# A change to a kernel

A Trainium2 kernel in Tile for eight cores. Each change is traced through the code before it is run; then its result is given, and at the end why.

## The inputs

From the reference program:

~~~python
D_MODEL = 1024
BATCH = 1
SEQ = 1024
DEPTH = 2
MEM_LEN = 256
EPS = 1e-6
Q_BLOCK = 128
A_HEADS = 8
A_QK_DIM = 64
A_V_DIM = 2 * A_QK_DIM
A_WIDTH = A_HEADS * A_V_DIM
B_WIDTH = D_MODEL // 2
CONV_W = 3
C_HEADS = 12
C_DIM = 128
C_WIDTH = C_HEADS * C_DIM
X_HEADS = 4
X_DIM = 128
X_WIDTH = X_HEADS * X_DIM
EVEN_MIX = A_WIDTH + B_WIDTH + X_WIDTH
ODD_MIX = C_WIDTH + X_WIDTH
EVEN_IN = 4 * A_WIDTH + 4 * B_WIDTH + 2 * X_WIDTH
ODD_IN = 4 * C_WIDTH + C_HEADS + 2 * X_WIDTH
kernel_name = "hybrid_diffattn_shortconv_fox_memxattn"
_drawn_inputs = setup_float32
def setup_float32(seed: int = 0) -> dict:
    key = jax.random.key(0)
    ks = jax.random.split(key, 32)
    it = iter(range(32))
    ne = (DEPTH + 1) // 2
    no = DEPTH // 2
    def nrm(shape, scale):
        return scale * jax.random.normal(ks[next(it)], shape, jnp.float32)
    def gain(shape):
        return 1.0 + 0.02 * jax.random.normal(ks[next(it)], shape, jnp.float32)
    return {
        "x": nrm((BATCH, SEQ, D_MODEL), 1.0),
        "mem": nrm((BATCH, MEM_LEN, D_MODEL), 1.0),
        "e_norm_g": gain((ne, D_MODEL)),
        "e_w_in": nrm((ne, D_MODEL, EVEN_IN), D_MODEL ** -0.5),
        "e_w_out": nrm((ne, EVEN_MIX, D_MODEL), EVEN_MIX ** -0.5),
        "e_a_q_norm_g": gain((ne, A_QK_DIM)),
        "e_a_k_norm_g": gain((ne, A_QK_DIM)),
        "e_a_lambda": nrm((ne, 4, A_QK_DIM), 0.1),
        "e_a_out_norm_g": gain((ne, A_V_DIM)),
        "e_b_conv_w": nrm((ne, CONV_W, B_WIDTH), CONV_W ** -0.5),
        "e_b_conv_b": nrm((ne, B_WIDTH), 0.02),
        "e_x_q_norm_g": gain((ne, X_DIM)),
        "e_x_k_norm_g": gain((ne, X_DIM)),
        "e_mem_norm_g": gain((ne, D_MODEL)),
        "e_w_mem_kv": nrm((ne, D_MODEL, 2 * X_WIDTH), D_MODEL ** -0.5),
        "o_norm_g": gain((no, D_MODEL)),
        "o_w_in": nrm((no, D_MODEL, ODD_IN), D_MODEL ** -0.5),
        "o_w_out": nrm((no, ODD_MIX, D_MODEL), ODD_MIX ** -0.5),
        "o_c_q_norm_g": gain((no, C_DIM)),
        "o_c_k_norm_g": gain((no, C_DIM)),
        "o_c_forget_b": 3.0 + nrm((no, C_HEADS), 0.5),
        "o_x_q_norm_g": gain((no, X_DIM)),
        "o_x_k_norm_g": gain((no, X_DIM)),
        "o_mem_norm_g": gain((no, D_MODEL)),
        "o_w_mem_kv": nrm((no, D_MODEL, 2 * X_WIDTH), D_MODEL ** -0.5),
    }
def setup_float32(seed=0):
    import zlib
    import numpy as np
    out = dict(_drawn_inputs(seed))
    spreads = {}
    factors = {'e_norm_g': 3.353,
     'e_a_q_norm_g': 8.0,
     'e_a_k_norm_g': 8.0,
     'e_a_out_norm_g': 8.0,
     'e_b_conv_b': 8.0,
     'e_x_q_norm_g': 8.0,
     'e_x_k_norm_g': 8.0,
     'e_mem_norm_g': 8.0,
     'o_norm_g': 8.0,
     'o_c_q_norm_g': 8.0,
     'o_c_k_norm_g': 8.0,
     'o_x_q_norm_g': 8.0,
     'o_x_k_norm_g': 8.0,
     'o_mem_norm_g': 8.0}
    for name, (base, spread) in spreads.items():
        noise = np.random.default_rng([zlib.crc32(name.encode()), seed]).standard_normal(out[name].shape)
        drawn = base * np.exp(spread * noise) if base else spread * noise
        out[name] = __import__('jax').numpy.asarray(drawn.astype(out[name].dtype))
    for name, factor in factors.items():
        out[name] = (out[name] * factor).astype(out[name].dtype)
    return out
def setup_inputs():
    return {k: jnp.asarray(v).astype(jnp.bfloat16) for k, v in setup_float32(0).items()}
~~~

## The kernel

This version passes the check below. Parts that the changes do not touch are left out, as marked.

~~~python
import contextlib
import math
import concourse.bass as bass
from concourse import mybir
F32 = mybir.dt.float32
F16 = mybir.dt.float16
BF16 = mybir.dt.bfloat16
ALU = mybir.AluOpType
ACT = mybir.ActivationFunctionType
AX = mybir.AxisListType
GROUPS = [list(range(8))]
EPS = 1e-6
BIG = 1.0e30
def bc(ap, axis, n):
    a = ap.unsqueeze(axis)
    shape = list(a.shape)
    shape[axis] = n
# ... lines 18 to 24 stand in the diff
        while tasks and tasks[0][0] <= tick:
            active.append(tasks.pop(0)[1])
# ... lines 27 to 37 stand in the diff
        active = alive
        tick += 1
def kernel(tc, ins, outs):
    nc = tc.nc
    out = outs[0]
    pid_s = nc.sync.partition_id()
    pid_v = nc.vector.partition_id()
    pid_p = nc.tensor.partition_id()
    par_v, pair_v = pid_v % 2, pid_v // 2
    par_s, pair_s = pid_s % 2, pid_s // 2
    par_p = pid_p % 2
    v, s, g, pe = nc.vector, nc.scalar, nc.gpsimd, nc.tensor
    x, mem = ins["x"], ins["mem"]
    with contextlib.ExitStack() as st:
        cp = st.enter_context(tc.sbuf_pool(name="cp", bufs=1))
# ... lines 53 to 63 stand in the diff
            return pT.tile([128, 1024 if dt != F32 else 512], dt, name="tps")
        def colload(dst, src, off, k0=0, k1=8):
            nc.sync.dma_start(out=dst, in_=src[128 * k0:128 * k1, bass.ds(off, 128)].rearrange("(k p) c -> p k c", p=128))
        xt, memt = [None] * 8, [None] * 2
        W0c = wp.tile([128, 8, 1024], F16, name="W0c", tag="W0c")
        W0 = W0c[:, :, 0:512]
        Wc = W0c[:, :, 512:1024].rearrange("p k (b c) -> p k b c", b=4)
        Wx = wp.tile([128, 8, 256], F16, name="Wx", tag="Wx")
        Wm = [wp.tile([128, 8, 256], F16, name="Wm0", tag="Wm"), None]
        WO0 = wp.tile([128, 16, 1024], BF16, name="WO0", tag="WO")
        xs = wp.tile([128, 1024], BF16, name="xs")
        XT = wp.tile([128, 6, 1024], BF16, name="XT", tag="W1")
        W1_ = [None]
        n_x = [0]
        W1s = wp.tile([128, 8, 512], BF16, name="W1s")
        Wf = wp.tile([128, 8, 12], BF16, name="Wf")
        wi0, wi1 = ins["e_w_in"][0], ins["o_w_in"][0]
# ... lines 81 to 83 left out
        def loadx(t):
            xt[t] = xtile(f"xt{t}")
            nc.sync.dma_start(out=xt[t], in_=x[0, 128 * t:128 * (t + 1), :])
        prow = cp.tile([64, 128], BF16, name="prow")
        prows = {}
        def row(name, src, r, n=1):
# ... lines 90 to 105 left out
        small.append(lambda: nc.sync.dma_start(out=prow[40:43, :], in_=ins["e_b_conv_w"][0][:, bass.ds(pair_s * 128, 128)]))
        small.append(lambda: nc.sync.dma_start(out=prow[43:44, :], in_=ins["e_b_conv_b"][0:1, bass.ds(pair_s * 128, 128)]))
        gout = cp.tile([128, 128], BF16, name="gout")
        lamr = cp.tile([128, 256], BF16, name="lamr")
        fb = cp.tile([128, 12], BF16, name="fb")
        small.append(lambda: nc.sync.dma_start(out=gout[:], in_=ins["e_a_out_norm_g"][0].partition_broadcast(128)))
        small.append(lambda: nc.sync.dma_start(out=lamr[:], in_=ins["e_a_lambda"][0].rearrange("a d -> (a d)").partition_broadcast(128)))
        small.append(lambda: nc.sync.dma_start(out=fb[:], in_=ins["o_c_forget_b"][0].partition_broadcast(128)))
        def some(n):
            for _ in range(n):
                if small:
                    small.pop(0)()
        v.memset(prow[:], 0.0)
# ... lines 119 to 127 stand in the diff
        for t in range(2):
            memt[t] = xtile(f"memt{t}")
            nc.sync.dma_start(out=memt[t], in_=mem[0, 128 * t:128 * (t + 1), :])
            some(3)
        loadx(3)
        for b in range(2):
            colload(Wm[0][:, :, 128 * b:128 * (b + 1)].bitcast(BF16), ins["e_w_mem_kv"][0], pair_s * 128 + 512 * b)
        some(99)
        def loader():
            loadx(4)
            for b in range(2):
                colload(Wx[:, :, 128 * b:128 * (b + 1)].bitcast(BF16), wi0, pair_s * 128 + 6144 + 512 * b)
# ... lines 140 to 142 left out
            for b in (1, 0, 2, 3):
                colload(Wc[:, :, b, :].bitcast(BF16), wi0, pair_s * 128 + 4096 + 512 * b)
# ... lines 145 to 161 left out
        def load_W1(src):
            nc_off = [hA, hA + 1536, hB + 1536, hA + 3072, hB + 3072, hA + 4608]
            W1 = W1_[0] = wp.tile([128, 8, 768], BF16, name="W1", tag="W1")
            gate(Wf[0:1, 0, 0:1], src)
            nc.sync.dma_start(out=Wf[:], in_=wi1[:, 6144:6156].rearrange("(k p) c -> p k c", p=128))
            for i, off in enumerate(nc_off):
                gate(W1[0:1, 0, 128 * i:128 * i + 1], src)
                colload(W1[:, :, 128 * i:128 * (i + 1)], wi1, off)
        def load_W1s(src):
            for i, off in enumerate([hB, pair_s * 128 + 6156, hB + 4608, pair_s * 128 + 6668]):
                gate(W1s[0:1, 0, 128 * i:128 * i + 1], src)
                colload(W1s[:, :, 128 * i:128 * (i + 1)], wi1, off)
            Wm[1] = wp.tile([128, 8, 256], F16, name="Wm1", tag="Wm")
            for b in range(2):
                d = Wm[1][:, :, 128 * b:128 * (b + 1)].bitcast(BF16)
                gate(d[0:1, 0, 0:1], src)
                colload(d, ins["o_w_mem_kv"][0], pair_s * 128 + 512 * b)
        ones16 = cp.tile([128, 128], F16, name="ones16")
        g.memset(ones16[:], 1.0)
        id16 = cp.tile([128, 128], F16, name="id16")
        g.affine_select(out=id16[:], in_=ones16[:], compare_op=ALU.is_equal, fill=0.0, base=0,
                        pattern=[[-1, 128]], channel_multiplier=1)
        idb = cp.tile([128, 128], BF16, name="idb")
        g.tensor_copy(out=idb[:], in_=id16[:])
        nhalf = cp.tile([128, 8], F32, name="nhalf")
        g.memset(nhalf[:], -0.5)
        def rstd(dst, src, n):
# ... lines 189 to 207 stand in the diff
        cmask = cp.tile([128, 128], BF16, name="cmask")
        g.affine_select(out=cmask[:], in_=zb[:, 0:128], compare_op=ALU.is_ge, fill=BIG, base=0,
                        pattern=[[-1, 128]], channel_multiplier=1)
        sl8 = cp.tile([128, 8], F32, name="sl8")
        for h in range(8):
            v.memset(sl8[:, h:h + 1], 2.0 ** (-(h + 1)))
        slope = cp.tile([128, 1], F32, name="slope")
        v.tensor_copy(out=slope[:], in_=sl8[:, bass.ds(pid_v, 1)])
        AL = wp.tile([128, 1024], F32, name="AL", tag="AL")
        g.iota(AL[:], pattern=[[1, 1024]], base=0, channel_multiplier=0, allow_small_or_imprecise_dtypes=True)
        v.tensor_scalar(out=AL[:], in0=AL[:], scalar1=slope[:], scalar2=-1.0, op0=ALU.mult, op1=ALU.mult)
# ... lines 219 to 223 left out
        P = {}
        pcol = cp.tile([128, 64], F32, name="pcol")
        ge, gme, gmo, go = (pcol[:, 8 * i_:8 * i_ + 8] for i_ in range(4))
        def pcols(a, b):
            tp = tps(BF16)
            if a == 0:
                pe.transpose(tp[:, 0:8], grow[:], idb[0:8, 0:8])
            else:
                pe.transpose(tp[:, 0:64], prow[:], idb[0:64, 0:64])
            v.tensor_copy(out=pcol[:, a:b], in_=tp[:, a:b])
# ... lines 234 to 240 left out
        def params1():
# ... lines 242 to 251 left out
            nlam = cp.tile([128, 1], F32, name="nlam")
# ... lines 253 to 255 left out
        def params2():
            P["gX0"] = prod("gX0", "exq", "exk", 128 ** -0.5)
            P["gC1"] = prod("gC1", "ocq", "ock", -(128 ** -0.5))
            P["gX1"] = prod("gX1", "oxq", "oxk", 128 ** -0.5)
            P["cwf"], P["cbf"] = pcol[:, 40:43], pcol[:, 43:44]
            xsT = wp.tile([128, 8, 128], BF16, name="xsT")
            P["xsT"] = xsT
        def resid():
            tp = tps(BF16)
            for k in range(8):
                pe.transpose(tp[:, 128 * k:128 * (k + 1)], xs[:, 128 * k:128 * (k + 1)], idb[:])
            v.tensor_copy(out=P["xsT"][:], in_=tp[:].rearrange("p (k q) -> p k q", k=8))
        def consts1():
            smask2 = cp.tile([128, 2, 256], BF16, name="smask2")
# ... lines 270 to 272 left out
            smask = cp.tile([128, 256], BF16, name="smask")
            v.tensor_copy(out=smask[:], in_=smask2[:, bass.ds(par_v, 1), :].rearrange("p a b -> p (a b)"))
            onesb = cp.tile([128, 8], BF16, name="onesb")
            g.memset(onesb[:], 1.0)
            idf = cp.tile([64, 64], F32, name="idf")
            g.tensor_copy(out=idf[:], in_=id16[0:64, 0:64])
            P["onesb"], P["idf"] = onesb, idf
            onesf = cp.tile([128, 128], F32, name="onesf")
            g.memset(onesf[:], 1.0)
            tri = cp.tile([128, 128], F32, name="tri")
# ... lines 283 to 310 stand in the diff
            for t in range(2):
# ... lines 312 to 323 stand in the diff
            yield
            tp = tps()
            for t in range(2):
                pe.transpose(tp[:, 128 * t:128 * (t + 1)], kn[:, t, :], id16[:])
            v.tensor_copy(out=mkT[l][:], in_=tp[:, 0:256])
        def silu2(src, n, name, bufs=2, scale=0.5):
# ... lines 330 to 336 stand in the diff
            l = w3.tile([128, 1], F32, name="l" + name)
            s.activation(out=Pt[:, 0:n], in_=ps, func=ACT.Exp, bias=nm[:], scale=sign, accum_out=l[:])
            rl = w3.tile([128, 1], F32, name="rl" + name)
            v.reciprocal(out=rl[:], in_=l[:])
            return Pt, rl
        def rowmax(ps, name):
            nm = w3.tile([128, 1], F32, name="nm" + name)
            v.tensor_reduce(out=nm[:], in_=ps, axis=AX.X, op=ALU.max, negate=True)
            return nm
        def biasmax(ps, bias, name):
            nm = w3.tile([128, 1], F32, name="nm" + name)
            v.tensor_tensor_reduce(out=ps, in0=ps, in1=bias, scale=1.0, scalar=3.0e38, op0=ALU.add, op1=ALU.min, accum_out=nm[:])
            return nm
        def head_norm(src, a, d, name):
            qsq = w2.tile([128, a, d], F32, name="qsq" + name, tag="qsq", bufs=1)
            s.activation(out=qsq[:], in_=src, func=ACT.Square)
            qss = w3.tile([128, a], F32, name="qss" + name)
            v.tensor_reduce(out=qss[:], in_=qsq[:], axis=AX.X, op=ALU.add)
            rstd(qss[:], qss[:], d)
            return qss
        def pv_finish(Pt, rl, nblk, vfn, gz, dst, on_act):
            tp = tps()
# ... lines 359 to 363 left out
            else:
                v.tensor_copy(out=PT[:, 0:128 * nblk], in_=tp[:, 0:128 * nblk])
            yield
            o = tps(F32)
            for kb in range(nblk):
                pe.matmul(o[:, 0:128], lhsT=PT[:, 128 * kb:128 * (kb + 1)], rhs=vfn(kb), start=(kb == 0), stop=(kb == nblk - 1))
            y = w3.tile([128, 128], F16, name="y")
            v.scalar_tensor_tensor(out=y[:], in0=o[:, 0:128], scalar=rl[:], in1=gz, op0=ALU.mult, op1=ALU.mult)
            yield
            y_out(y, dst)
        def y_out(y, dst):
            tp2 = tps()
            pe.transpose(tp2[:, 0:128], y[:], id16[:])
            v.tensor_copy(out=dst, in_=tp2[:, 0:128].rearrange("p (c r) -> p c r", c=4))
        ys = [[wp.tile([128, 8, 128], F16, name=f"ys{l}{h}", tag=f"ys{h}") for h in range(2)] for l in range(2)]
        h1 = [wp.tile([128, 8, 64], F32, name=f"h1{h}") for h in range(2)]
        def xattn(l, i, qT, gz):
            ps = prj()
            pe.matmul(ps[:, 0:256], lhsT=qT, rhs=mkT[l][:], start=True, stop=True)
            nm = rowmax(ps[:, 0:256], "x")
            Pt, rl = exp_rows(ps[:, 0:256], 256, nm, "x", 256, sign=1.0)
            yield
            a = i % 2
# ... lines 387 to 408 stand in the diff
            for k in range(8):
                pe.matmul(ps[:], lhsT=uT[h][:, k, c0:c0 + 128], rhs=W0[:, k, :], start=(k == 0), stop=(k == 7))
# ... lines 411 to 417 stand in the diff
            gz = w3.tile([128, 128], F32, name="gzd", bufs=4)
            g.tensor_tensor(out=gz[:], in0=z[:], in1=P["goutf"][:], op=ALU.mult)
            yield
            qn = w2.tile([128, 4, 64], F16, name="qn")
            v.tensor_tensor(out=qn[:], in0=qk, in1=bc(qss[:], 2, 64), op=ALU.mult)
            yield
            tp = tps()
            qf = qn[:].rearrange("p a d -> p (a d)")
            for b in range(2):
                pe.transpose(tp[:, 128 * b:128 * (b + 1)], qf[:, 128 * b:128 * (b + 1)], id16[:])
            Qs = [Q0[j][t % 3] for j in range(2)]
            v.tensor_copy(out=K0[:, 128 * t:128 * (t + 1)], in_=tp[:, 128:256])
            for j in range(2):
                r0 = 64 * j
                v.tensor_scalar(out=Qs[j][r0:r0 + 64, :], in0=tp[r0:r0 + 64, 0:128], scalar1=P["gA0"][r0:r0 + 64, :], scalar2=None, op0=ALU.mult)
            yield
# ... lines 434 to 440 stand in the diff
                pe.matmul(S[:, 128 * t:n], lhsT=idb[:], rhs=cmask[:], start=False, stop=True)
                nm = biasmax(S[:, 0:n], AL[:, 0:n], f"d{j}")
                Ps.append(exp_rows(S[:, 0:n], n, nm, f"d{j}", 1024))
# ... lines 444 to 450 stand in the diff
            AT = w2.tile([128, 1024], F16, name="PT", bufs=2)
            for q0 in range(0, t + 1, 4):
                q1 = min(t + 1, q0 + 4)
                ap = tps(F32)
                for kb in range(q0, q1):
                    for j in range(2):
                        pe.matmul(ap[:, 128 * (kb - q0):128 * (kb - q0 + 1)], lhsT=Ps[j][0][:, 128 * kb:128 * (kb + 1)], rhs=D[j][:],
                                  start=(j == 0), stop=(j == 1))
                s.copy(out=AT[:, 128 * q0:128 * q1], in_=ap[:, 0:128 * (q1 - q0)])
            yield
            o = prj()
            for kb in range(t + 1):
                pe.matmul(o[:, 0:128], lhsT=AT[:, 128 * kb:128 * (kb + 1)], rhs=QKVZ[kb][:, 256:384], start=(kb == 0), stop=(kb == t))
            jk = w2.tile([128, 1024], BF16, name="osq", tag="junk", bufs=1)
            oss = w3.tile([128, 1], F32, name="oss")
            s.activation(out=jk[:, 0:128], in_=o[:, 0:128], func=ACT.Square, accum_out=oss[:])
            og = w3.tile([128, 128], F32, name="og", bufs=2)
            v.tensor_tensor(out=og[:], in0=o[:, 0:128], in1=gz[:], op=ALU.mult)
# ... lines 469 to 475 stand in the diff
        def x0(i):
            h, a = i // 2, i % 2
# ... lines 478 to 490 stand in the diff
            rstd(qss[:], qss[:], 128)
            z = silu2(A[:, 128:256], 128, "x")
            yield
            qn = w2.tile([128, 128], F16, name="xn")
            v.tensor_scalar(out=qn[:], in0=A[:, 0:128], scalar1=qss[:], scalar2=None, op0=ALU.mult)
            yield
            tp = tps()
            pe.transpose(tp[:, 0:128], qn[:], id16[:])
            xqT = w2.tile([128, 128], F16, name="xqT")
            s.activation(out=xqT[:], in_=tp[:, 0:128], func=ACT.Copy, scale=P["gX0"][:])
            yield
            yield from xattn(0, i, xqT[:], z[:])
# ... lines 503 to 509 stand in the diff
                ps = prj()
                for a in range(2):
                    for k in range(8):
# ... lines 513 to 536 stand in the diff
            with tc.collective(replica_groups=GROUPS, shared_outs=[dst], sems=1) as cc:
                (recv,) = cc.sems
                inc = cc.remote_dma_broadcast_einops(dst, src, remote_sem=recv, rearrange="R p S f -> S p R f")
                cc.wait_inc(recv, inc, acquire=[dst])
        def allg(src, dst, pat):
            with tc.collective(replica_groups=GROUPS, shared_outs=[dst], sems=1) as cc:
                (recv,) = cc.sems
                inc = cc.remote_dma_broadcast_einops(dst, src, remote_sem=recv, repeat=pat)
                cc.wait_inc(recv, inc, acquire=[dst])
# ... lines 546 to 549 left out
        def outproj(l, h, WO):
            rY = wp.tile([128, 8, 128], F16, name=f"rY{l}{h}", tag=f"rY{h}")
            a2a(ys[l][h][:], rY[:])
            P["rY"] = rY
# ... lines 554 to 556 left out
            ps = prj()
            for m in range(8):
                for i, (rh, row_) in enumerate(kts):
                    pe.matmul(ps[:, 64 * m:64 * m + 64], lhsT=WO[:, row_, 128 * m:128 * m + 128], rhs=rh,
                              start=(i == 0), stop=(i == 15))
                if m == 3:
# ... lines 563 to 569 stand in the diff
                if ps is None:
                    yield
            if h == 0:
                load_W1(P["rY"][0:1, 0, 0:1])
            hT = h1[h]
            p3 = ps[:].rearrange("p (k q) -> p k q", k=8)
            v.tensor_tensor(out=hT[:], in0=p3, in1=P["xsT"][:, :, 64 * h:64 * h + 64], op=ALU.add)
            sq = w2.tile([128, 8, 64], BF16, name="hsq", tag="hsq", bufs=1)
            s.activation(out=sq[:], in_=hT[:], func=ACT.Square)
            hg = w2.tile([128, 8, 64], F32, name="hg", tag="hg", bufs=1)
            v.tensor_tensor(out=hg[:], in0=hT[:], in1=bc(go, 2, 64), op=ALU.mult)
            yield
            pm = prj()
            for k in range(8):
                pe.matmul(pm[0:64, 0:1], lhsT=sq[:, k, :], rhs=P["onesb"][:, 0:1], start=(k == 0), stop=(k == 7))
            rs = w2.tile([64, 1], F32, name="rs")
            v.tensor_scalar(out=rs[:], in0=pm[0:64, 0:1], scalar1=1.0 / 1024, scalar2=EPS, op0=ALU.mult, op1=ALU.add)
            g.tensor_tensor(out=rs[:], in0=rs[:], in1=nhalf[0:64, 0:1], op=ALU.pow)
            yield
            rb = prj()
# ... lines 590 to 596 stand in the diff
        K1 = wp.tile([128, 2, 1024], F16, name="K1", tag="Wx")
        QKV1 = [None] * 8
        VZ1 = [wp.tile([128, 256], F16, name=f"vz{t}") for t in range(8)]
        Bc = [wp.tile([128, 1024], F32, name=f"Bc{j}", tag=("AL", "Bc1")[j]) for j in range(2)]
        lf = wp.tile([128, 8, 2], F32, name="lf")
        pre = wp.tile([128, 8, 2], F32, name="pre")
        def gates(h):
            if h == 0:
                load_W1s(uR[0][0:1, 0, 0, 0:1])
                Wf2 = cp.tile([128, 8, 2], F16, name="Wf2")
                fb2 = cp.tile([128, 2], F32, name="fb2")
                for j, c in ((0, pair_v * 3 + par_v * 2), (1, pair_v * 3 + 1)):
                    v.tensor_copy(out=Wf2[:, :, j], in_=Wf[:, :, bass.ds(c, 1)].rearrange("p k o -> p (k o)"))
                    v.tensor_copy(out=fb2[:, j:j + 1], in_=fb[:, bass.ds(c, 1)])
                P["Wf2"], P["fb2"] = Wf2, fb2
                v.memset(pre[:, 0, :], 0.0)
            else:
                WO1[0] = wp.tile([128, 16, 1024], BF16, name="WO1", tag="WO")
                for a in range(4):
                    gate(WO1[0][0:1, 4 * a, 0:1], uR[1][0:1, 0, 0, 0:1])
# ... lines 617 to 633 stand in the diff
            v.tensor_scalar(out=fm[:], in0=fx[:], scalar1=0.0, scalar2=None, op0=ALU.min)
            fa = w2.tile([128, 4, 2], F32, name="fa")
            v.scalar_tensor_tensor(out=fa[:], in0=fm[:], scalar=2.0, in1=fx[:], op0=ALU.mult, op1=ALU.subtract)
            s.activation(out=fa[:], in_=fa[:], func=ACT.Exp)
            s.activation(out=fa[:], in_=fa[:], func=ACT.Ln, bias=1.0)
            v.tensor_tensor(out=lf[:, 4 * h:4 * h + 4, :], in0=fm[:], in1=fa[:], op=ALU.subtract)
            for t in range(4 * h, min(7, 4 * h + 4)):
                v.tensor_tensor(out=pre[:, t + 1, :], in0=pre[:, t, :], in1=lf[:, t, :], op=ALU.add)
            yield
            pc = tps(F32)
            pe.matmul(pc[:, 0:8], lhsT=P["tri"][:], rhs=lf[:, 4 * h:4 * h + 4, :].rearrange("p a b -> p (a b)"), start=True, stop=False)
            pe.matmul(pc[:, 0:8], lhsT=P["onesf"][:], rhs=pre[:, 4 * h:4 * h + 4, :].rearrange("p a b -> p (a b)"), start=False, stop=True)
            cum = w2.tile([128, 8], F32, name="cum")
            v.tensor_copy(out=cum[:], in_=pc[:, 0:8])
            spl = w2.tile([128, 3, 8], BF16, name="spl")
            for i in range(3):
                v.tensor_copy(out=spl[:, i, :], in_=cum[:])
                if i < 2:
                    v.tensor_tensor(out=cum[:], in0=cum[:], in1=spl[:, i, :], op=ALU.subtract)
            yield
            for j in range(2):
                pb = tps(F32)
                for t in range(4):
                    for i in range(3):
                        pe.matmul(pb[:, 128 * t:128 * t + 128], lhsT=spl[:, i, 2 * t + j:2 * t + j + 1].broadcast_to([128, 128]),
                                  rhs=idb[:], start=(i == 0), stop=(i == 2))
                s.copy(out=Bc[j][:, 512 * h:512 * h + 512], in_=pb[:])
# ... lines 661 to 667 stand in the diff
            pe.matmul(S[:, mlo:n], lhsT=idb[:], rhs=mask, start=False, stop=True)
            nm = biasmax(S[:, 0:n], Bc[j][:, 0:n], f"d{j}")
            Pt, rl = exp_rows(S[:, 0:n], n, nm, f"d{j}", 1024)
# ... lines 671 to 683 stand in the diff
            qk = A[:, 0:384].rearrange("p (a d) -> p a d", a=3)
            qss = head_norm(qk, 3, 128, "1")
            gz = silu2(VZ1[t][:, 128:256], 128, "d", scale=1.0)
            yield
            qn = w2.tile([128, 3, 128], F16, name="qn1")
            v.tensor_tensor(out=qn[:], in0=qk, in1=bc(qss[:], 2, 128), op=ALU.mult)
            yield
            tp = tps()
            for b in range(3):
                pe.transpose(tp[:, 128 * b:128 * (b + 1)], qn[:, b, :], id16[:])
            qT = w2.tile([128, 128], F16, name="qT1")
            s.activation(out=qT[:], in_=tp[:, 0:128], func=ACT.Copy, scale=P["gC1"][:])
            v.tensor_copy(out=K1[:, :, 128 * t:128 * (t + 1)], in_=tp[:, 128:384].rearrange("p (j q) -> p j q", j=2))
            yield
            a, e = (t % 4) // 2, t % 2
            yield from fox(1, qT[:], 0, t + 1, cmask[:], 128 * t, lambda kb: QKV1[kb][:, 384:512], gz[:],
                           ys[1][h][:, 4 * a:4 * a + 4, 32 * e:32 * e + 32])
        def b1(i):
# ... lines 702 to 708 stand in the diff
            qss = head_norm(qk, 2, 128, "2")
            gz = silu2(A[:, 256:512], 256, "b", bufs=1)
            yield
            qn = w2.tile([128, 2, 128], F16, name="qn2")
            v.tensor_tensor(out=qn[:], in0=qk, in1=bc(qss[:], 2, 128), op=ALU.mult)
            yield
            tp = tps()
            for b in range(2):
                pe.transpose(tp[:, 128 * b:128 * (b + 1)], qn[:, b, :], id16[:])
            qT = w2.tile([128, 2, 128], F16, name="qT2")
            s.activation(out=qT[:, 0, :], in_=tp[:, 0:128], func=ACT.Copy, scale=P["gC1"][:])
            s.activation(out=qT[:, 1, :], in_=tp[:, 128:256], func=ACT.Copy, scale=P["gX1"][:])
            yield
            gb = fox(1, qT[:, 0, :], 1, 2 * i + 2, P["smask"][:], 256 * i, lambda kb: VZ1[kb][:, 0:128], gz[:, 0:128],
# ... lines 723 to 725 left out
            while live:
                for q in list(live):
                    try:
                        next(q)
# ... lines 730 to 733 left out
        def exch1(h):
            ps = None
            for ps in outproj(1, h, WO1[0]):
                if ps is None:
                    yield
            h2T = w2.tile([128, 8, 64], BF16, name="h2T", tag="hsq", bufs=1)
            v.tensor_tensor(out=h2T[:], in0=ps[:].rearrange("p (k q) -> p k q", k=8), in1=h1[h][:], op=ALU.add)
            yield
# ... lines 742 to 748 stand in the diff
            fin = wp.tile([64, 8, 1024], BF16, name=f"fin{h}", tag="W0c")
            allg(h2[:], fin[:], "R p f -> S p R f")
            yield
            for a in range(2):
                for e in range(2):
                    r0 = 512 * h + 256 * a + 128 * e
# ... lines 755 to 760 left out
        tasks = [(2 * t, tile0(t)) for t in range(4)] + [(9 + 2 * t, tile0(4 + t)) for t in range(4)]
        tasks += [(2, loader())]
        tasks += [(1, mem_norm(0)), (2, mem_norm(1)), (4, mem_kv(0)), (3, once(consts1)), (9, once(resid))]
        tasks += [(6, x0(0)), (10, x0(1)), (8, conv(0)), (15, x0(2)), (19, x0(3)), (17, conv(1))]
        tasks += [(17, exch0(0)), (26, exch0(1))]
        T1 = 26
        tasks += [(T1, gates(0)), (T1 + 1, mem_kv(1))]
        tasks += [(T1 + 1 + 2 * t, tile1(t)) for t in range(4)]
        tasks += [(T1 + 3, b1(0)), (T1 + 7, b1(1))]
        T2 = T1 + 9
        tasks += [(T2, gates(1))]
# ... lines 772 to 775 stand in the diff
~~~

## The check

Each version is built for the chip and then run in the instruction-level simulator with its race detector on. The run must end, and the outputs must be finite and agree with the reference within bounds. A version can fail by a data race, a semaphore race, a deadlock, NaN or inf, wrong values, a read of memory that it has not written, or a refusal by the build. The simulator fills memory that was never written with NaN and refuses most reads of bytes that still belong to an earlier tile. Tile gives a tile its slot at its first write; tiles of one tag take their slots in the order in which the code first writes them, while other ready work may be reordered; a deadlock over slots is found when the kernel is built.

## Change 1, to the kernel above

~~~diff
--- before.py
+++ after.py
@@ -18,7 +18,7 @@
     return a.broadcast_to(shape)
 def input_shard_spec():
     return {}
-def run(tc, tasks):
+def run(tasks):
     tasks = sorted(tasks, key=lambda a: a[0])
     active, tick = [], 0
     while tasks or active:
@@ -27,11 +27,7 @@
         alive = []
         for gen in active:
             try:
-                if gen.gi_code.co_name.startswith("exch"):
-                    with tc.high_priority():
-                        next(gen)
-                else:
-                    next(gen)
+                next(gen)
                 alive.append(gen)
             except StopIteration:
                 pass
@@ -53,11 +49,16 @@
         wp = st.enter_context(tc.sbuf_pool(name="wp", bufs=1))
         w2 = st.enter_context(tc.sbuf_pool(name="w2", bufs=2))
         w3 = st.enter_context(tc.sbuf_pool(name="w3", bufs=3))
-        pS = st.enter_context(tc.psum_pool(name="pS", bufs=2))
+        pS = st.enter_context(tc.psum_pool(name="pS", bufs=1))
         pP = st.enter_context(tc.psum_pool(name="pP", bufs=2))
         pT = st.enter_context(tc.psum_pool(name="pT", bufs=2))
-        def big(p=128):
-            return pS.tile([p, 1024], F32, name="big")
+        SB = pS.tile([128, 2048], F32, name="big")
+        n_s = [0]
+        def big(n):
+            w_ = 2 if n > 512 else 1
+            i = (n_s[0] + w_ - 1) // w_ * w_ % 4
+            n_s[0] = i + w_
+            return SB[:, 512 * i:512 * (i + w_)]
         def prj():
             return pP.tile([128, 512], F32, name="prj")
         def tps(dt=F16):
@@ -119,9 +120,10 @@
         grow = cp.tile([8, 128], BF16, name="grow")
         loadx(0)
         nc.sync.dma_start(out=grow[:], in_=ins["e_norm_g"][0].rearrange("(k p) -> k p", p=128))
-        for b in range(4):
-            colload(W0[:, :, 128 * b:128 * (b + 1)].bitcast(BF16), wi0, pid_s * 128 + 1024 * b)
-            some(2)
+        for k in range(0, 8, 4):
+            for b in range(4):
+                colload(W0[:, k:k + 4, 128 * b:128 * (b + 1)].bitcast(BF16), wi0, pid_s * 128 + 1024 * b, k, k + 4)
+        some(8)
         for t in (1, 2):
             loadx(t)
             some(3)
@@ -189,19 +191,19 @@
             w_ = dst.shape[1]
             g.tensor_scalar(out=dst, in0=src, scalar1=1.0 / n, scalar2=EPS, op0=ALU.mult, op1=ALU.add)
             g.tensor_tensor(out=dst, in0=dst, in1=nhalf[:, 0:w_] if dst.shape[0] == 128 else nhalf[0:dst.shape[0], 0:w_], op=ALU.pow)
-        uT = [wp.tile([128, 8, 514], F16, name=f"uT{h}", tag=f"uT{h}") for h in range(2)]
+        uT = [wp.tile([128, 8, 514], BF16, name=f"uT{h}", tag=f"uT{h}") for h in range(2)]
         K0 = wp.tile([128, 1024], F16, name="K0")
         QKVZ = [wp.tile([128, 512], F16, name=f"qkvz{t}") for t in range(8)]
         Q0 = [[wp.tile([128, 128], F16, name=f"Q0{j}_{b}") for b in range(3)] for j in range(2)]
-        def norm_tok(src, p, name):
+        rsx = cp.tile([128, 9], F32, name="rsx")
+        rsm = cp.tile([128, 2], F32, name="rsm")
+        rsm5 = cp.tile([128, 2], F32, name="rsm5")
+        g.memset(rsx[:, 0:1], 0.0)
+        def rms_tok(src, dst):
             jk = w2.tile([128, 1024], BF16, name="sqj", tag="junk", bufs=1)
             ss = w3.tile([128, 1], F32, name="ss")
-            s.activation(out=jk[0:p], in_=src, func=ACT.Square, accum_out=ss[0:p])
-            rstd(ss[0:p], ss[0:p], 1024)
-            yield None
-            un = w2.tile([128, 1024], F16, name="un")
-            v.tensor_scalar(out=un[0:p], in0=src, scalar1=ss[0:p], scalar2=None, op0=ALU.mult)
-            yield un
+            s.activation(out=jk[:], in_=src, func=ACT.Square, accum_out=ss[:])
+            rstd(dst, ss[:], 1024)
         v.memset(uT[0][:, :, 0:2], 0.0)
         zb = cp.tile([128, 256], BF16, name="zb")
         g.memset(zb[:], 0.0)
@@ -283,28 +285,25 @@
             g.affine_select(out=tri[:], in_=onesf[:], compare_op=ALU.is_ge, fill=0.0, base=0,
                             pattern=[[1, 128]], channel_multiplier=-1)
             P["smask"], P["onesf"], P["tri"] = smask, onesf, tri
-        def fold(W, gk, k, w, on_act=False):
+        def fold(W, gk, k, eng):
             wk = W[:, k] if len(W.shape) == 3 else W[:, k].rearrange("p a b -> p (a b)")
-            if on_act:
+            if eng is s:
                 s.activation(out=wk, in_=wk.bitcast(BF16), func=ACT.Copy, scale=gk[:, k:k + 1])
             else:
-                v.tensor_scalar(out=wk, in0=wk.bitcast(BF16), scalar1=gk[:, k:k + 1], scalar2=None, op0=ALU.mult)
-        mT = wp.tile([128, 8, 256], F16, name="mT")
+                eng.tensor_scalar(out=wk, in0=wk.bitcast(BF16), scalar1=gk[:, k:k + 1], scalar2=None, op0=ALU.mult)
+        mT = wp.tile([128, 8, 256], BF16, name="mT")
         mkT = [wp.tile([128, 256], F16, name=f"mkT{l}") for l in range(2)]
         mv = [wp.tile([128, 2, 128], F16, name=f"mv{l}") for l in range(2)]
         def mem_norm(t):
-            gen = norm_tok(memt[t], 128, "m")
-            next(gen)
-            yield
-            un = next(gen)
-            yield
-            tp = tps()
-            for k in range(8):
-                pe.transpose(tp[:, 128 * k:128 * (k + 1)], un[:, 128 * k:128 * (k + 1)], id16[:])
+            rms_tok(memt[t], rsm[:, t:t + 1])
+            g.tensor_scalar(out=rsm5[:, t:t + 1], in0=rsm[:, t:t + 1], scalar1=0.5, scalar2=None, op0=ALU.mult)
+            tp = tps(BF16)
+            for k in range(8):
+                pe.transpose(tp[:, 128 * k:128 * (k + 1)], memt[t][:, 128 * k:128 * (k + 1)], idb[:])
             s.copy(out=mT[:, :, 128 * t:128 * (t + 1)], in_=tp[:].rearrange("p (k q) -> p k q", k=8))
         def mem_kv(l):
             for k in range(8):
-                fold(Wm[l], (gme, gmo)[l], k, 256)
+                fold(Wm[l], (gme, gmo)[l], k, g)
             yield
             ps = prj()
             pr = ps[:].rearrange("p (t c) -> p t c", t=2)
@@ -312,12 +311,13 @@
                 for k in range(8):
                     pe.matmul(pr[:, t, :], lhsT=mT[:, k, 128 * t:128 * (t + 1)], rhs=Wm[l][:, k, :],
                               start=(k == 0), stop=(k == 7))
-            s.activation(out=mv[l][:], in_=pr[:, :, 128:256], func=ACT.Copy, scale=0.5)
             ksq = w2.tile([128, 2, 128], F32, name="ksq", tag="qsq", bufs=1)
-            s.activation(out=ksq[:], in_=pr[:, :, 0:128], func=ACT.Square)
             kss = w3.tile([128, 2], F32, name="kss")
-            v.tensor_reduce(out=kss[:], in_=ksq[:], axis=AX.X, op=ALU.add)
+            for t in range(2):
+                s.activation(out=mv[l][:, t, :], in_=pr[:, t, 128:256], func=ACT.Copy, scale=rsm5[:, t:t + 1])
+                s.activation(out=ksq[:, t, :], in_=pr[:, t, 0:128], func=ACT.Square, scale=rsm[:, t:t + 1], accum_out=kss[:, t:t + 1])
             rstd(kss[:], kss[:], 128)
+            g.tensor_tensor(out=kss[:], in0=kss[:], in1=rsm[:], op=ALU.mult)
             yield
             kn = w2.tile([128, 2, 128], F16, name="kn")
             v.tensor_tensor(out=kn[:], in0=pr[:, :, 0:128], in1=bc(kss[:], 2, 128), op=ALU.mult)
@@ -330,7 +330,7 @@
             th = w2.tile([128, n], F32, name="th" + name, bufs=bufs)
             s.activation(out=th[:], in_=src, func=ACT.Tanh, scale=scale)
             z = w3.tile([128, n], F32, name="z" + name, bufs=1 if name == "c" else 3 if name in "dx" else 2)
-            v.scalar_tensor_tensor(out=z[:], in0=th[:], scalar=1.0, in1=src, op0=ALU.add, op1=ALU.mult)
+            g.scalar_tensor_tensor(out=z[:], in0=th[:], scalar=1.0, in1=src, op0=ALU.add, op1=ALU.mult)
             return z
         def exp_rows(ps, n, nm, name, w, sign=-1.0):
             Pt = w2.tile([128, w], F16, name="P" + name)
@@ -387,22 +387,19 @@
             yield from pv_finish(Pt, rl, 2, lambda kb: mv[l][:, kb, :], gz, ys[l][i // 2][:, 4 * a:4 * a + 4, 64:96], True)
         def tile0(t):
             h, c0 = t // 4, 2 + 128 * (t % 4)
-            gen = norm_tok(xt[t], 128, "t")
-            next(gen)
-            yield
-            un = next(gen)
-            yield
-            tp = tps()
-            for k in range(8):
-                pe.transpose(tp[:, 128 * k:128 * (k + 1)], un[:, 128 * k:128 * (k + 1)], id16[:])
+            rms_tok(xt[t], rsx[:, 1 + t:2 + t])
+            if t == 0:
+                pcols(0, 8)
+            tp = tps(BF16)
+            for k in range(8):
+                pe.transpose(tp[:, 128 * k:128 * (k + 1)], xt[t][:, 128 * k:128 * (k + 1)], idb[:])
             v.tensor_copy(out=uT[h][:, :, c0:c0 + 128], in_=tp[:].rearrange("p (k q) -> p k q", k=8))
             if t == 3:
                 v.tensor_copy(out=uT[1][:, :, 0:2], in_=uT[0][:, :, 512:514])
             yield
             if t == 0:
-                pcols(0, 8)
                 for k in range(8):
-                    fold(W0, ge, k, 512)
+                    fold(W0, ge, k, s if k % 2 else v)
                 pcols(8, 64)
                 params()
             ps = prj()
@@ -411,7 +408,7 @@
             if t == 0:
                 params1()
             A = QKVZ[t]
-            s.copy(out=A[:], in_=ps[:])
+            s.activation(out=A[:], in_=ps[:], func=ACT.Copy, scale=rsx[:, 1 + t:2 + t])
             qk = A[:, 0:256].rearrange("p (a d) -> p a d", a=4)
             qss = head_norm(qk, 4, 64, "d")
             z = silu2(A[:, 384:512], 128, "d")
@@ -434,7 +431,7 @@
             n = 128 * (t + 1)
             Ps = []
             for j in range(2):
-                S = big()
+                S = big(n)
                 for c in range(0, n, 512):
                     c1 = min(n, c + 512)
                     pe.matmul(S[:, c:c1], lhsT=Qs[j][:], rhs=K0[:, c:c1], start=True, stop=c1 != n)
@@ -444,7 +441,7 @@
             D = []
             for j in range(2):
                 d = w3.tile([128, 128], F16, name=f"diag{j}")
-                v.tensor_scalar(out=d[:], in0=id16[:], scalar1=Ps[j][1][:], scalar2=P["nlam"][:] if j else None,
+                g.tensor_scalar(out=d[:], in0=id16[:], scalar1=Ps[j][1][:], scalar2=P["nlam"][:] if j else None,
                                 op0=ALU.mult, **(dict(op1=ALU.mult) if j else {}))
                 D.append(d)
             yield
@@ -469,7 +466,7 @@
             rstd(oss[:], oss[:], 128)
             yield
             y = w3.tile([128, 128], F16, name="y")
-            v.tensor_scalar(out=y[:], in0=og[:], scalar1=oss[:], scalar2=None, op0=ALU.mult)
+            g.tensor_scalar(out=y[:], in0=og[:], scalar1=oss[:], scalar2=None, op0=ALU.mult)
             yield
             a, e = (t % 4) // 2, t % 2
             y_out(y, ys[0][h][:, 4 * a:4 * a + 4, 32 * e:32 * e + 32])
@@ -478,13 +475,15 @@
             if i == 0:
                 params2()
                 for k in range(8):
-                    fold(Wx, ge, k, 256)
+                    fold(Wx, ge, k, g)
                 yield
             ps = prj()
             for k in range(8):
                 pe.matmul(ps[:, 0:256], lhsT=uT[h][:, k, bass.ds(par_p * 128 + (256 * a + 2), 128)], rhs=Wx[:, k, :], start=(k == 0), stop=(k == 7))
+            rsp = w3.tile([128, 1], F32, name="rsp")
+            v.tensor_copy(out=rsp[:], in_=rsx[:, bass.ds(par_v + (1 + 2 * i), 1)])
             A = w2.tile([128, 256], F16, name="xqz")
-            s.copy(out=A[:], in_=ps[:, 0:256])
+            s.activation(out=A[:], in_=ps[:, 0:256], func=ACT.Copy, scale=rsp[:])
             jk = w2.tile([128, 1024], BF16, name="xsq", tag="junk", bufs=1)
             qss = w3.tile([128, 1], F32, name="xss")
             s.activation(out=jk[:, 0:128], in_=A[:, 0:128], func=ACT.Square, accum_out=qss[:])
@@ -503,7 +502,7 @@
         def conv(h):
             if h == 0:
                 for k in range(8):
-                    fold(Wc, ge, k, 512, on_act=True)
+                    fold(Wc, ge, k, g)
                 yield
             pss = {}
             def proj(b, off, n):
@@ -513,24 +512,43 @@
                         pe.matmul(ps[:, n * a:n * a + n], lhsT=Wc[:, k, b, :],
                                   rhs=uT[h][:, k, bass.ds(par_p * 128 + (256 * a + off), n)], start=(k == 0), stop=(k == 7))
                 return ps[:, 0:2 * n].rearrange("p (a q) -> p a q", a=2)
+            hl = w2.tile([128, 2, 5], BF16, name="hl")
+            r5 = rsx[:, 4 * h:4 * h + 5]
+            g.tensor_copy(out=hl[:, 0, :], in_=r5)
+            g.tensor_tensor(out=hl[:, 1, :], in0=r5, in1=hl[:, 0, :], op=ALU.subtract)
+            pr = prj()
+            for a in range(2):
+                for o_, n_, sh, c_ in ((2, 128, 1, 0), (0, 2, 0, 126)):
+                    for j in range(2):
+                        pe.matmul(pr[:, 130 * a + o_:130 * a + o_ + n_],
+                                  lhsT=hl[:, j, bass.ds(par_p + (2 * a + sh), 1)].broadcast_to([128, 128]),
+                                  rhs=idb[:, c_:c_ + n_], start=(j == 0), stop=(j == 1))
+            R = w2.tile([128, 2, 130], F32, name="Rr", bufs=1)
+            s.copy(out=R[:], in_=pr[:, 0:260].rearrange("p (a q) -> p a q", a=2))
+            R2 = R[:, :, 2:130]
+            yield
             pc = proj(1, 0, 130)
             bcs = w2.tile([128, 2, 130], F32, name="bcs", bufs=1)
-            s.copy(out=bcs[:], in_=pc)
+            v.tensor_tensor(out=bcs[:], in0=pc, in1=R[:], op=ALU.mult)
             yield
             ph = proj(0, 0, 130)
             tt = w2.tile([128, 2, 130], F32, name="tt", bufs=1)
             v.tensor_tensor(out=tt[:], in0=ph, in1=bcs[:], op=ALU.mult)
+            g.tensor_tensor(out=tt[:], in0=tt[:], in1=R[:], op=ALU.mult)
             yield
             cwf, cbf = P["cwf"], P["cbf"]
             c0 = w2.tile([128, 2, 128], F32, name="c0", bufs=1)
-            v.tensor_scalar(out=c0[:], in0=tt[:, :, 2:130], scalar1=cwf[:, 2:3], scalar2=cbf[:], op0=ALU.mult, op1=ALU.add)
-            v.scalar_tensor_tensor(out=c0[:], in0=tt[:, :, 1:129], scalar=cwf[:, 1:2], in1=c0[:], op0=ALU.mult, op1=ALU.add)
-            v.scalar_tensor_tensor(out=c0[:], in0=tt[:, :, 0:128], scalar=cwf[:, 0:1], in1=c0[:], op0=ALU.mult, op1=ALU.add)
+            g.tensor_scalar(out=c0[:], in0=tt[:, :, 2:130], scalar1=cwf[:, 2:3], scalar2=cbf[:], op0=ALU.mult, op1=ALU.add)
+            g.scalar_tensor_tensor(out=c0[:], in0=tt[:, :, 1:129], scalar=cwf[:, 1:2], in1=c0[:], op0=ALU.mult, op1=ALU.add)
+            g.scalar_tensor_tensor(out=c0[:], in0=tt[:, :, 0:128], scalar=cwf[:, 0:1], in1=c0[:], op0=ALU.mult, op1=ALU.add)
+            g.tensor_tensor(out=c0[:], in0=c0[:], in1=R2, op=ALU.mult)
             pbb = proj(2, 2, 128)
             v.tensor_tensor(out=c0[:], in0=pbb, in1=c0[:], op=ALU.mult)
             yield
             pbz = proj(3, 2, 128)
-            z = silu2(pbz.rearrange("p a q -> p (a q)"), 256, "c", bufs=1)
+            zf = w2.tile([128, 2, 128], F32, name="zf", tag="bcs", bufs=1)
+            v.tensor_tensor(out=zf[:], in0=pbz, in1=R2, op=ALU.mult)
+            z = silu2(zf[:].rearrange("p a q -> p (a q)"), 256, "c", bufs=1)
             v.scalar_tensor_tensor(out=ys[0][h][:, :, 96:128], in0=z[:].rearrange("p (s r) -> p s r", s=8), scalar=0.5,
                                    in1=c0[:].rearrange("p a (c r) -> p (a c) r", c=4), op0=ALU.mult, op1=ALU.mult)
         def a2a(src, dst):
@@ -563,7 +581,8 @@
                     yield
             yield ps
         uR = [None, None]
-        u1 = [None, None]
+        def ut(h, t, k):
+            return uR[h][:, 4 * (t // 2):4 * (t // 2) + 4, k, 32 * (t % 2):32 * (t % 2) + 32]
         def exch0(h):
             ps = None
             for ps in outproj(0, h, WO0):
@@ -590,7 +609,7 @@
             pe.matmul(rb[:, 0:64], lhsT=rs[:].broadcast_to([64, 128]), rhs=P["idf"][:], start=True, stop=True)
             uS = w2.tile([128, 8, 64], F16, name="uS", bufs=1)
             v.tensor_tensor(out=uS[:], in0=hg[:], in1=bc(rb[:, 0:64], 1, 8), op=ALU.mult)
-            uR[h] = wp.tile([128, 8, 8, 64], F16, name=f"uR{h}", tag="uR")
+            uR[h] = wp.tile([128, 8, 8, 64], F16, name=f"uR{h}", tag=f"uT{h}")
             allg(uS[:], uR[h][:], "R p k f -> S p R k f")
             yield
         WO1 = [None]
@@ -617,17 +636,10 @@
                     nc.sync.dma_start(
                         out=WO1[0][:, 4 * a:4 * a + 4, :],
                         in_=ins["o_w_out"][0][512 * a:512 * a + 512, :].rearrange("(k p) c -> p k c", p=128))
-            u1[h] = wp.tile([128, 8, 514], F16, name=f"u1{h}", tag=f"uT{h}")
-            for t in range(4):
-                a, e = t // 2, t % 2
-                src = uR[h][:, 4 * a:4 * a + 4, :, 32 * e:32 * e + 32].rearrange("p c k r -> p k c r")
-                dst = u1[h][:, :, 128 * t:128 * t + 128].rearrange("p k (c r) -> p k c r", c=4)
-                v.tensor_copy(out=dst, in_=src)
-            yield
             pf = tps(F32)
             for t in range(4):
                 for k in range(8):
-                    pe.matmul(pf[:, 2 * t:2 * t + 2], lhsT=u1[h][:, k, 128 * t:128 * t + 128], rhs=P["Wf2"][:, k, :], start=(k == 0), stop=(k == 7))
+                    pe.matmul(pf[:, 2 * t:2 * t + 2], lhsT=ut(h, t, k), rhs=P["Wf2"][:, k, :], start=(k == 0), stop=(k == 7))
             fx = w2.tile([128, 4, 2], F32, name="fx")
             v.tensor_tensor(out=fx[:], in0=pf[:, 0:8].rearrange("p (a b) -> p a b", a=4), in1=bc(P["fb2"][:], 1, 4), op=ALU.add)
             fm = w2.tile([128, 4, 2], F32, name="fm")
@@ -661,7 +673,7 @@
             yield
         def fox(l, qT, j, nblk, mask, mlo, vfn, gz, dst):
             n = 128 * nblk
-            S = big()
+            S = big(n)
             for c in range(0, n, 512):
                 c1 = min(n, c + 512)
                 pe.matmul(S[:, c:c1], lhsT=qT, rhs=K1[:, j, c:c1], start=True, stop=not (mlo < c1))
@@ -671,13 +683,13 @@
             yield
             yield from pv_finish(Pt, rl, nblk, vfn, gz, dst, j == 1)
         def tile1(t):
-            h, c0 = t // 4, 128 * (t % 4)
+            h = t // 4
             ps, ps2 = prj(), prj()
             W1 = W1_[0]
             for k in range(8):
-                pe.matmul(ps[:], lhsT=u1[h][:, k, c0:c0 + 128], rhs=W1[:, k, 0:512], start=(k == 0), stop=(k == 7))
-            for k in range(8):
-                pe.matmul(ps2[:, 0:256], lhsT=u1[h][:, k, c0:c0 + 128], rhs=W1[:, k, 512:768], start=(k == 0), stop=(k == 7))
+                pe.matmul(ps[:], lhsT=ut(h, t % 4, k), rhs=W1[:, k, 0:512], start=(k == 0), stop=(k == 7))
+            for k in range(8):
+                pe.matmul(ps2[:, 0:256], lhsT=ut(h, t % 4, k), rhs=W1[:, k, 512:768], start=(k == 0), stop=(k == 7))
             A = QKV1[t] = wp.tile([128, 512], F16, name=f"qkv1{t}", tag=f"qkvz{t}")
             s.copy(out=A[:], in_=ps[:])
             s.activation(out=VZ1[t][:], in_=ps2[:, 0:256], func=ACT.Copy, scale=0.5)
@@ -702,7 +714,7 @@
             h, a = i // 2, i % 2
             ps = prj()
             for k in range(8):
-                pe.matmul(ps[:], lhsT=u1[h][:, k, bass.ds(par_p * 128 + 256 * a, 128)], rhs=W1s[:, k, :], start=(k == 0), stop=(k == 7))
+                pe.matmul(ps[:], lhsT=uR[h][:, 4 * a:4 * a + 4, k, bass.ds(par_p * 32, 32)], rhs=W1s[:, k, :], start=(k == 0), stop=(k == 7))
             A = w2.tile([128, 512], F16, name="bqz")
             s.copy(out=A[:], in_=ps[:])
             qk = A[:, 0:256].rearrange("p (a d) -> p a d", a=2)
@@ -742,7 +754,7 @@
             tp = tps(BF16)
             for k in range(8):
                 pe.transpose(tp[0:64, 128 * k:128 * k + 128], h2T[:, k, :], idb[:])
-            h2 = w2.tile([64, 1024], BF16, name="h2", tag="un")
+            h2 = w2.tile([64, 1024], BF16, name="h2", bufs=1)
             s.copy(out=h2[:, 0:512], in_=tp[0:64, 0:512])
             v.tensor_copy(out=h2[:, 512:1024], in_=tp[0:64, 512:1024])
             yield
@@ -772,4 +784,4 @@
         tasks += [(T2 + 1 + 2 * t, tile1(4 + t)) for t in range(4)]
         tasks += [(T2 + 3, b1(2)), (T2 + 7, b1(3))]
         tasks += [(T2 + 6, exch1(0)), (T2 + 16, exch1(1))]
-        run(tc, tasks)
+        run(tasks)
~~~

### Trace

1. The hunks, in order.
   - `run` loses `tc` and its `high_priority` branch; every task is now advanced by a plain `next(gen)`.
   - `pS` goes to bufs=1 with one tile `SB` [128,2048] F32, handed out by `big(n)` in 512-column pieces.
   - W0 is loaded in two k halves of four blocks.
   - `uT` becomes BF16; `norm_tok` becomes `rms_tok`; `rsx`, `rsm`, `rsm5` are new columns.
   - `fold` takes an engine; `mT` becomes BF16; `mem_norm` is rewritten; `mem_kv` scales by `rsm` and `rsm5`.
   - `silu2` moves its last op to GpSimd.
   - `tile0`, `x0` and `conv` apply the row scale after the projection; `conv` builds `R`.
   - Some `tensor_scalar` ops (`diag`, `y`) move to GpSimd.
   - `u1` goes; `uR[h]` takes tag `uT{h}` and is read directly through `ut`.
   - `h2` gets its own bufs=1 slot; the last call is `run(tasks)`.

2. PSUM space and the ring. `SB` is 2048 × 4 = 8192 B, four banks; before it was two tiles of two banks. `pP` and `pT` keep two each, so 4 + 2 + 2 = 8 banks. For n=128 from `n_s`=0: w_=1, i=0, then `n_s`=1. For n=640 at `n_s`=1: w_=2, i=(1+1)//2*2%4=2, `n_s`=4. For n=1024 at `n_s`=4: (5//2*2)%4=0. No slice passes column 2048, and each 512-column chunk starts on a bank. The Trainium skill's PSUM page states that a `first_mm` matmul clears the whole bank it writes; each S owns its banks until the next round, and reuse is an overlap within the one tile, which the tracker orders. This closes.

3. GpSimd operands. The skill's PSUM page states that GpSimd cannot touch PSUM. `silu2` now runs `g.scalar_tensor_tensor(... in1=src ...)`. Is any `src` in PSUM? `tile0` gives `A[:, 384:512]`, an SBUF tile; `x0` gives `A[:, 128:256]`; `tile1` gives `VZ1[t]`; `b1` gives `A`. `conv` used `pbz`, which is PSUM, but the new line passes `zf`, written by Vector from `pbz`. In `conv` the other GpSimd ops read `tt`, `c0`, `R`, `R2`, `r5`, `hl`, `cwf`, `cbf`, `Wc` and `ge`, all SBUF; the products with `pbb` and `ph` stay on `v`. The `diag` and `y` ops read `id16`, `Ps[j][1]`, `P["nlam"]`, `og` and `oss`, all SBUF. No operand breaks the rule.

4. Mixed matmul dtypes. `uT` BF16 meets W0 in F16. The existing `pe.matmul(ps[:, 64 * m:64 * m + 64], lhsT=WO[:, row_, ...]` has WO in BF16 beside `rY` in F16, so two 2-byte dtypes already meet in the passing version. The transposes use `tps(BF16)` with `idb`, so output matches input.

5. Row scales. `rsx` has nine columns: column 0 is zeroed by `g.memset(rsx[:, 0:1], 0.0)`, and column 1+t is written by `tile0(t)`. `x0(i)` reads column `par_v + 1 + 2*i`, the scale of token tile 2i+par. `conv(h)` reads `rsx[:, 4*h:4*h+5]`, columns 0–4 or 4–8; for h=0, `conv(0)` starts at tick 8 and tile 3 at tick 6, so columns 1–4 are written first. For h=1, `conv(1)` starts at 17 and tile 7 at 15. In `R`, offsets 2..129 use index 2a+par+1 and offsets 0..1 use index 2a+par with `idb[:, 126:128]`, the last two rows of the preceding tile. The largest index is 1+2+1=4, within five. Splitting into two BF16 parts keeps about 16 bits. The values hold.

6. `uR` in the `uT` slot. `uT` takes 8·514·2 = 8224 B, `uR` 8·8·64·2 = 8192 B. Old readers of `uT[0]` (`tile0` 0–3, `x0(0)`, `x0(1)`, `conv(0)`) are traced from ticks 0 to 10, well before `exch0(0)`, which starts at 17. The copy `uT[1][:, :, 0:2]` from `uT[0]` is in tile 3. For h=1, `conv(1)` at 17 and `x0(3)` at 19 precede `exch0(1)` at 26. `ut(h, t, k)` for t=3 picks ranks 4..7 and columns 32..63, the same indices as the removed copy. The slot sharing closes.

7. The task protocol. `run` does `for gen in active: try: next(gen)` and catches only `StopIteration`. Every second element of a task must therefore be an iterator. Which bodies still contain a `yield` after the diff? `tile0` keeps the one after the `t == 3` copy and later ones. `mem_kv` keeps its own. `conv` keeps several, and `x0` too. `gates` loses one, and others remain.

8. `mem_norm` next. Its old body held two bare `yield` lines. The new body is, in full, `rms_tok(memt[t], rsm[:, t:t + 1])`, `g.tensor_scalar(out=rsm5...)`, `tp = tps(BF16)`, the loop of `pe.transpose`, and the context line `s.copy(out=mT[:, :, 128 * t:128 * (t + 1)], ...)`. Then `def mem_kv(l):` begins. Both `yield` lines are in the removed part and none is added. The hunk header gives 25 new lines, and the printed lines number 25, so nothing is hidden there. Without a `yield`, `mem_norm` is an ordinary function.

9. Is it wrapped at the call? The task line is `tasks += [(1, mem_norm(0)), (2, mem_norm(1)), (4, mem_kv(0)), (3, once(consts1)), (9, once(resid))]`. It is outside every hunk, so it stands. `consts1` and `resid`, which are plain functions, go through `once`; `mem_norm` does not. Building the list thus calls `mem_norm(0)` and `mem_norm(1)` at once, emitting their instructions early, and stores `(1, None)` and `(2, None)`.

10. Running it. At tick 0 `run` advances `tile0(0)`. At tick 1 `active.append(tasks.pop(0)[1])` appends `None`; `next(None)` raises a `TypeError`, since `None` is no iterator. The `except StopIteration` does not take it. The exception leaves `run` while the kernel is still being traced, on every schedule, before any program reaches the simulator.

11. Remaining places. The `XT` slots are read no later than before, since Square and transposes now share the first tick of a tile. `h2` is a plain bufs=1 tile with two uses, the second waiting for the first exchange. Nothing there competes.

12. Weighing: the arithmetic, the ring, the slot sharing and the engine choices hold on the printed lines. The certain fault is `mem_norm` having become a non-generator while its task entry still calls it bare. It is met during construction, so the forecast is a kernel that cannot be built; of the offered outcomes the build failure fits.

Verdict before the run: the build refuses it (chance of passing: 4 in 100).

### Result

The version was refused by the build.

~~~text
ValueError: I-345: Engine Pool is invalid for TensorScalarPtr instruction. Must be DVE. A scalar_tensor_tensor runs only on the Vector engine (DVE), and the compiler refuses the program. Use nc.vector.scalar_tensor_tensor
~~~

## Why change 1 failed

Another version passed the same check. Against the failing version (the hunks that bear on the fault; 3 others are left out):

~~~diff
--- before.py
+++ after.py
@@ -300,6 +300,7 @@
             tp = tps(BF16)
             for k in range(8):
                 pe.transpose(tp[:, 128 * k:128 * (k + 1)], memt[t][:, 128 * k:128 * (k + 1)], idb[:])
+            yield
             s.copy(out=mT[:, :, 128 * t:128 * (t + 1)], in_=tp[:].rearrange("p (k q) -> p k q", k=8))
         def mem_kv(l):
             for k in range(8):
@@ -330,7 +331,7 @@
             th = w2.tile([128, n], F32, name="th" + name, bufs=bufs)
             s.activation(out=th[:], in_=src, func=ACT.Tanh, scale=scale)
             z = w3.tile([128, n], F32, name="z" + name, bufs=1 if name == "c" else 3 if name in "dx" else 2)
-            g.scalar_tensor_tensor(out=z[:], in0=th[:], scalar=1.0, in1=src, op0=ALU.add, op1=ALU.mult)
+            v.scalar_tensor_tensor(out=z[:], in0=th[:], scalar=1.0, in1=src, op0=ALU.add, op1=ALU.mult)
             return z
         def exp_rows(ps, n, nm, name, w, sign=-1.0):
             Pt = w2.tile([128, w], F16, name="P" + name)
@@ -539,8 +540,8 @@
             cwf, cbf = P["cwf"], P["cbf"]
             c0 = w2.tile([128, 2, 128], F32, name="c0", bufs=1)
             g.tensor_scalar(out=c0[:], in0=tt[:, :, 2:130], scalar1=cwf[:, 2:3], scalar2=cbf[:], op0=ALU.mult, op1=ALU.add)
-            g.scalar_tensor_tensor(out=c0[:], in0=tt[:, :, 1:129], scalar=cwf[:, 1:2], in1=c0[:], op0=ALU.mult, op1=ALU.add)
-            g.scalar_tensor_tensor(out=c0[:], in0=tt[:, :, 0:128], scalar=cwf[:, 0:1], in1=c0[:], op0=ALU.mult, op1=ALU.add)
+            v.scalar_tensor_tensor(out=c0[:], in0=tt[:, :, 1:129], scalar=cwf[:, 1:2], in1=c0[:], op0=ALU.mult, op1=ALU.add)
+            v.scalar_tensor_tensor(out=c0[:], in0=tt[:, :, 0:128], scalar=cwf[:, 0:1], in1=c0[:], op0=ALU.mult, op1=ALU.add)
             g.tensor_tensor(out=c0[:], in0=c0[:], in1=R2, op=ALU.mult)
             pbb = proj(2, 2, 128)
             v.tensor_tensor(out=c0[:], in0=pbb, in1=c0[:], op=ALU.mult)
~~~

The rule comes from the message: a `scalar_tensor_tensor` "runs only on the Vector engine (DVE)", and "Engine Pool is invalid" for it.

The change moved three such calls to GpSimd: the `z` line in `silu2`, `g.scalar_tensor_tensor(out=z[:], in0=th[:], scalar=1.0, in1=src, ...)`, and the two `c0` tap lines in `conv`. The message does not name the call.

If the refusal comes as the instruction is issued, the `silu2` line is likely the first met. At tick 1 `run` advances `tile0(0)` into its second segment, which reaches `z = silu2(A[:, 384:512], 128, "d")` before the next `yield`. `conv(0)` starts only at tick 8.

The passing kernel wrote all three with `v.`, which protected it. Hunks 2 and 3 write them with `v.` again and so remove the cause; the remaining GpSimd `tensor_scalar` and `tensor_tensor` calls there stay. Operand memory played no part: `th`, `tt` and `c0` are SBUF tiles.

`mem_norm` without a `yield` is a second, separate fault. `None` joins `active` behind `tile0(0)` at tick 1, so with that timing the refusal precedes `next(None)`. Hunk 1 restores a `yield`; the `TypeError` itself was not run.

On a chip. The build refuses this version, so no program exists and nothing reaches a chip.

The trace in hindsight. The forecast was right, but it was reached by a wrong cause: `mem_norm`, not the engine of `scalar_tensor_tensor`.

Step 3 decided it: it quoted `g.scalar_tensor_tensor(... in1=src ...)` and tested only PSUM. "No operand breaks the rule" covers the operands only. Step 12's "the engine choices hold" is false: three calls are refused on Pool.

Step 6's "from ticks 0 to 10" is false: `conv(0)` starts at 8 and its last `proj(3, 2, 128)` reads `uT[0]` at tick 13, still before 17.

Step 10 omitted that `tile0(0)` runs before `None` at tick 1. Steps 7 to 9 on the missing `yield` hold in the code; the message shows nothing of them.

To carry over. When a change moves an op to another engine, check whether that engine takes the instruction itself, here `scalar_tensor_tensor` on Pool, and not only whether its operands lie in a memory the engine can reach.
